# A change to a kernel

A Trainium2 kernel in Tile. Each change is traced through the code before it is run; then its result is given, and at the end why.

## The inputs

From the reference program:

~~~python
D_MODEL = 1024
BATCH = 1
SEQ = 512
DEPTH = 1
CHUNK = 64
D_MIX = D_MODEL
GDN_HEADS = 4
GDN_HEAD_DIM = 128
GDN_WIDTH = GDN_HEADS * GDN_HEAD_DIM
SC_WIDTH = D_MIX - GDN_WIDTH
SC_GROUPS = 8
GDN_CONV = 4
SC_CONV = 3
D_FF = -(-8 * D_MODEL // (3 * 256)) * 256
RMS_EPS = 1e-6
L2_EPS = 1e-6
Q_OFF = 0
K_OFF = GDN_WIDTH
V_OFF = 2 * GDN_WIDTH
Z_OFF = 3 * GDN_WIDTH
A_OFF = 4 * GDN_WIDTH
BETA_OFF = A_OFF + GDN_HEADS
SCB_OFF = BETA_OFF + GDN_HEADS
SCC_OFF = SCB_OFF + SC_WIDTH
SCH_OFF = SCC_OFF + SC_WIDTH
D_IN = SCH_OFF + SC_WIDTH
SSM_D_INNER = D_MODEL
SSM_HEAD_DIM = 64
SSM_HEADS = SSM_D_INNER // SSM_HEAD_DIM
SSM_GROUPS = 4
SSM_STATE = 128
SSM_CONV = 4
SSM_CHUNK = 128
SSM_CONV_DIM = SSM_D_INNER + 2 * SSM_GROUPS * SSM_STATE
ATT_D = D_MODEL
ATT_HEAD_DIM = 64
ATT_HEADS = ATT_D // ATT_HEAD_DIM
ATT_BLOCK = 128
IN_SPLITS = (SSM_D_INNER, SSM_CONV_DIM, SSM_HEADS, ATT_D, ATT_D, ATT_D, ATT_HEADS, ATT_D, D_MODEL, D_MODEL)
_drawn_inputs = setup_inputs
def setup_inputs(seed=0):
    out = dict(first_inputs(seed))
    for name, value in second_inputs(seed + 1).items():
        if name != "x":
            out[name + "_2"] = value
    return out
def setup_inputs(seed=0):
    import zlib
    import numpy as np
    out = dict(_drawn_inputs(seed))
    spreads = {}
    factors = {'norm1_w': 4.298, 'gdn_norm_w': 48.699, 'norm2_w': 35.129, 'conv_b_2': 2.716}
    for name, (base, spread) in spreads.items():
        noise = np.random.default_rng([zlib.crc32(name.encode()), seed]).standard_normal(out[name].shape)
        drawn = base * np.exp(spread * noise) if base else spread * noise
        out[name] = __import__('jax').numpy.asarray(drawn.astype(out[name].dtype))
    for name, factor in factors.items():
        out[name] = (out[name] * factor).astype(out[name].dtype)
    return out
~~~

## The kernel

This version passes the check below. Parts that the changes do not touch are left out, as marked.

~~~python
import collections
import heapq
import concourse.bass as bass
from concourse import mybir
from concourse._compat import with_exitstack
F32 = mybir.dt.float32
F32R = mybir.dt.float32r
AF = mybir.ActivationFunctionType
ALU = mybir.AluOpType
AX = mybir.AxisListType
ADD, SUB, MUL, MAX = ALU.add, ALU.subtract, ALU.mult, ALU.max
P = 128
S = 512
D = 1024
KT = D // P
NT = S // P
EPS = 1e-6
GH = 4
SH = 16
CAPS = {"raw": 2, "hi": 3, "lo": 3, "pg": 69, "x4": 3, "sk": 4, "ps": 8}
TAP = None
class Op:
    __slots__ = ("eng", "fn", "dur", "tail", "prio", "deps", "succ", "nd", "ready", "allocs", "touch", "start", "end",
                 "func", "nbytes", "what", "idx")
class Program:
    LAT = {"PE": 200.0, "DVE": 150.0, "ACT": 160.0, "POOL": 120.0, "SP": 960.0}
    NEAR, FAR = 300, 2500
    WINDOW = ("pg", "ps")
    ANY = ("Copy", "Identity", "Square", "Abs")
    def __init__(self, nc, caps):
        self.nc = nc
        self.caps = caps
        self.ops = []
        self.acc = {}
        self.tiles = {}
        self.ntouch = {}
        self.keep = {}
        self.cls = {}
        self.shift = 0
        self.page_cls = ("m", 0)
    def reg(self, t, tag, cls=None, keep=0):
        if tag == "pg":
            cls, keep = self.page_cls
        self.tiles[t.name] = tag
        self.keep[t.name] = keep
        self.cls[t.name] = (tag, cls)
        return t
    @staticmethod
    def region(ap):
        shp = ap.tensor.shape
        f = 1
        for d in list(shp)[1:]:
            f *= d
        p0, f0 = divmod(ap.offset, f)
        f1 = f0 + 1
        for st, n in list(ap.ap)[1:]:
            f1 += st * (n - 1)
        return p0, p0 + ap.shape[0], f0, f1
    def cost(self, eng, m, args, kw, out, ins):
        n = 1
        for d in list(out.shape)[1:]:
            n *= d
        ptr = sum(93.0 for a in ins[1:] if a.shape[-1] == 1 and len(a.shape) == 2)
        psum = any(bass.MemoryType.PSUM in str(a.space) for a in ins + [out])
        if eng == "PE":
            if m == "transpose":
                return 109.0
            w = 1
            for d in list(ins[0].shape)[1:]:
                w *= d
            if ins[0].dtype == F32R:
                return max(n * 0.4217, w * 0.836, 20.0)
            return 2 * max(n * 0.836, w * 0.836, 25.0)
        if eng == "ACT":
            return n * 0.833 + (51 if psum else 94) + ptr + (93 if kw.get("accum_out") is not None else 0)
        if eng == "DVE":
            if m == "tensor_reduce":
                n = 1
                for d in list(ins[0].shape)[1:]:
                    n *= d
            if m == "reciprocal":
                return n * 6.25 + 68
            half = m in ("tensor_copy", "tensor_scalar", "memset") and not psum
            return n * (0.52 if half else 1.042) + 68 + (61 if ptr and m != "tensor_tensor" else 0)
        if eng == "POOL":
            if kw.get("op") == ALU.pow:
                return 180.0 * n + 60
            if m == "tensor_tensor":
                return 2.25 * n + 73
            return (0.78 if m == "memset" else 1.1) * n + 75
        return 60.0
    def record(self, eng, target, m, args, kw):
        aps, outs, ins = [], [], []
        args = [a[:] if type(a).__name__ == "Tile" else a for a in args]
        kw = {k: (a[:] if type(a).__name__ == "Tile" else a) for k, a in kw.items()}
        first = True
        for k, a in [(None, a) for a in args] + list(kw.items()):
            if type(a).__name__ != "AP":
                continue
            if k in ("out", "accum_out") or (k is None and first and "out" not in kw):
                outs.append(a)
                first = False
            else:
                ins.append(a)
        op = Op()
        i = len(self.ops)
        op.eng, op.func, op.tail, op.nbytes = eng, None, 0.0, 0
        if m == "dma_start":
            op.eng = "SP"
            target = self.nc.sync
            b = 4
            for d in outs[0].shape:
                b *= d
            op.nbytes = b
        op.dur = self.cost(op.eng, m, args, kw, outs[0], ins)
        if op.eng == "ACT":
            f = str(args[2]).split(".")[-1]
            op.func = None if f in self.ANY else f
        op.fn = lambda: getattr(target, m)(*args, **kw)
        op.prio = i + self.shift
        op.what = m + ' ' + outs[0].tensor.name
        op.deps, op.succ, op.allocs, op.touch = {}, [], [], []
        for a, w in [(a, True) for a in outs] + [(a, False) for a in ins]:
            name = a.tensor.name
            if name not in self.tiles:
                continue
            tag = self.tiles[name]
            if name not in self.ntouch:
                assert w, name
                self.ntouch[name] = 0
                if tag in self.caps:
                    op.allocs.append((tag, self.cls[name], self.keep[name]))
            if name not in op.touch:
                op.touch.append(name)
                self.ntouch[name] += 1
            p0, p1, f0, f1 = (0, 1 << 20, 0, 1 << 20) if tag in ("ps", "dram") else self.region(a)
            wr, rd = self.acc.setdefault(name, ([], []))
            for q0, q1, g0, g1, j in wr if not w else wr + rd:
                if q0 < p1 and p0 < q1 and g0 < f1 and f0 < g1 and j != i:
                    op.deps[j] = 1
            if w:
                wr[:] = [r for r in wr if not (p0 <= r[0] and r[1] <= p1 and f0 <= r[2] and r[3] <= f1)]
                rd[:] = [r for r in rd if not (p0 <= r[0] and r[1] <= p1 and f0 <= r[2] and r[3] <= f1)]
                wr.append((p0, p1, f0, f1, i))
            else:
                rd.append((p0, p1, f0, f1, i))
        self.ops.append(op)
    def engine(self, eng, target):
        prog = self
        class Rec:
            def __getattr__(self, m):
                return lambda *args, **kw: prog.record(eng, target, m, args, kw)
        return Rec()
    def order(self):
        ops = self.ops
        for i, op in enumerate(ops):
            op.nd = len(op.deps)
            op.ready = 0.0
            for j in op.deps:
                ops[j].succ.append(i)
        engs = ("PE", "DVE", "ACT", "POOL", "SP")
        free = {e: 0.0 for e in engs}
        fut = {e: [] for e in engs}
        avail = {e: [] for e in engs}
        used = {t: 0 for t in self.caps}
        line = {}
        for i, op in enumerate(ops):
            for t, c, _ in op.allocs:
                line.setdefault(c, collections.deque()).append(i)
        events = {t: [] for t in self.caps}
        blocked = {t: [] for t in self.caps}
        cnt = dict(self.ntouch)
        tend = {}
        ring = bw = 0.0
        low, far, done = 0, [], [False] * len(ops)
        func = None
        out = []
        for i, op in enumerate(ops):
            if op.nd == 0:
                heapq.heappush(fut[op.eng], (0.0, i))
        while len(out) < len(ops):
            best = None
            for e in engs:
                t = free[e]
                while fut[e] and fut[e][0][0] <= t:
                    _, i = heapq.heappop(fut[e])
                    heapq.heappush(avail[e], (ops[i].prio, i))
                if avail[e]:
                    s = t
                elif fut[e]:
                    s = fut[e][0][0]
                else:
                    continue
                if best is None or s < best[0]:
                    best = (s, e)
            if best is None:
                live = {}
                for n, t in self.tiles.items():
                    if t in ("pg", "ps") and 0 < cnt.get(n, 0) < self.ntouch.get(n, 0):
                        k = (t, n.split("_")[0])
                        live[k] = live.get(k, 0) + 1
                print(live)
                for t in blocked:
                    for i in blocked[t][:3]:
                        print(t, i, ops[i].eng, ops[i].what)
                raise RuntimeError("no slots")
            s, e = best
            while fut[e] and fut[e][0][0] <= s:
                _, i = heapq.heappop(fut[e])
                heapq.heappush(avail[e], (ops[i].prio, i))
            _, i = heapq.heappop(avail[e])
            op = ops[i]
            if any(t in self.WINDOW for t, _, _ in op.allocs):
                lim = i - (self.NEAR if e == "SP" else self.FAR)
                if lim > low:
                    heapq.heappush(far, (lim, i))
                    continue
            wait = None
            for t, c, keep in op.allocs:
                while events[t] and events[t][0] <= s:
                    heapq.heappop(events[t])
                    used[t] -= 1
                if line[c][0] != i or used[t] + keep >= self.caps[t]:
                    wait = t, line[c][0] == i
                    break
            if wait is not None:
                t, mine = wait
                if events[t] and mine:
                    heapq.heappush(fut[e], (events[t][0], i))
                else:
                    blocked[t].append(i)
                continue
            for t, c, _ in op.allocs:
                used[t] += 1
                line[c].popleft()
                for j in blocked[t]:
                    heapq.heappush(fut[ops[j].eng], (max(ops[j].ready, s), j))
                blocked[t] = []
            op.start = s
            d = op.dur
            if e == "ACT" and op.func is not None and op.func != func:
                d += 1283.0
                func = op.func
            free[e] = s + d
            end = s + d
            if e == "SP":
                ring = max(ring, s + 60.0) + 475.0
                bw = max(bw, ring + 625.0) + op.nbytes / 360.0
                end = bw
            op.end = end
            out.append(op)
            done[i] = True
            while low < len(ops) and done[low]:
                low += 1
            while far and far[0][0] <= low:
                _, j = heapq.heappop(far)
                heapq.heappush(fut[ops[j].eng], (max(ops[j].ready, s), j))
            for n in op.touch:
                cnt[n] -= 1
                tend[n] = max(tend.get(n, 0.0), end + self.LAT[e])
                if cnt[n] == 0:
                    t = self.tiles[n]
                    if t in events:
                        heapq.heappush(events[t], tend[n])
                        for j in blocked[t]:
                            heapq.heappush(fut[ops[j].eng], (max(ops[j].ready, tend[n]), j))
                        blocked[t] = []
            for j in op.succ:
                o = ops[j]
                lat = 0.0 if o.eng == e and e != "SP" else self.LAT[e] + (60.0 if o.eng == "PE" else 0.0)
                o.ready = max(o.ready, end + lat)
                o.nd -= 1
                if o.nd == 0:
                    heapq.heappush(fut[o.eng], (o.ready, j))
        self.length = max(op.end for op in ops)
        return out
@with_exitstack
def hybrid_kernel(
    ctx, tc,
    x, c, w_ada, b_ada, norm1_w, w_in, conv_qkv_w, A_log, dt_bias, gdn_norm_w, conv_short_w,
    w_out, norm2_w, w_gate, w_up, w_down, norm_f_w, pre_norm_g_2, w_in_2, conv_w_2, conv_b_2,
    dt_bias_2, a_log_2, d_skip_2, ssm_norm_g_2, fgate_b_2, w_branch_ssm_2, w_branch_att_2,
    w_out_2, post_norm_g_2, out,
):
    nc = tc.nc
    caps = dict(CAPS)
    prog = Program(nc, caps)
    V, A, G = prog.engine("DVE", nc.vector), prog.engine("ACT", nc.scalar), prog.engine("POOL", nc.gpsimd)
    T, Q = prog.engine("PE", nc.tensor), prog.engine("SP", nc.sync)
    tt, stt, tsc = V.tensor_tensor, V.scalar_tensor_tensor, V.tensor_scalar
    def pool(name, bufs, **kw):
        return ctx.enter_context(tc.tile_pool(name=name, bufs=bufs, **kw))
    cp = pool("cp", 1)
    sms = pool("sms", 2)
    pools = {t: pool(t, n) for t, n in CAPS.items() if t != "ps"}
    psp = pool("psp", CAPS["ps"], space=bass.MemoryType.PSUM)
    drp = pool("drp", 1, space=bass.MemoryType.DRAM)
    uid = [0]
    def nm(s):
        uid[0] += 1
        return f"{s}_{uid[0]}"
    def tagged(tag, s, shape, dtype=F32):
        return prog.reg(pools[tag].tile(list(shape), dtype, tag=tag, name=nm(s)), tag)
    def pg(s, dtype=F32, shape=(P, S)):
        return tagged("pg", s, shape, dtype)
    def x4(s, shape, dtype=F32):
        return tagged("x4", s, shape, dtype)
    def const(s, shape, dtype=F32):
        return prog.reg(cp.tile(list(shape), dtype, tag=s, name=s), "const")
    def small(s, shape, dtype=F32):
        if s in ("fs", "Pt", "adaacc", "jk1", "jk2"):
            return tagged("sk", s, shape, dtype)
        caps["s_" + s] = 2
        return prog.reg(sms.tile(list(shape), dtype, tag="s_" + s, name=nm(s)), "s_" + s)
    def dram(s, shape):
        return prog.reg(drp.tile(list(shape), F32, tag=s, name=s), "dram")
    def psg(keep=3):
        return prog.reg(psp.tile([P, S], F32, tag="ps", name=nm("ps")), "ps", "g" if keep else "m", keep)
    def psm():
        return psg(0)
    def act(o, i, func, **kw):
        return A.activation(o, i, func, **kw)
    def mm(o, lhsT, rhs, start=True, stop=True):
        T.matmul(o, lhsT, rhs, start=start, stop=stop)
    def tr(o, i):
        n = i.shape[0]
        T.transpose(o, i, ident[:n, :n])
    def tap(name, ap):
        if TAP is not None:
            TAP(Q, nc, name, ap)
    ident = const("ident", [P, P])
    ones = const("ones", [P, P])
# ... lines 333 to 353 left out
    where = {}
    def stage(name, ap, rows, which):
        nonlocal n1, n2
        if which == 1:
            Q.dma_start(st1[n1:n1 + rows, :], ap)
            where[name] = (1, n1, rows)
            n1 += rows
        else:
            Q.dma_start(st2[n2:n2 + rows, :], ap)
            where[name] = (2, n2, rows)
            n2 += rows
    stage("c", c.rearrange("a (k p) -> (a k) p", p=P), 8, 1)
    stage("b_ada", b_ada.rearrange("a (k p) -> (a k) p", p=P), 48, 1)
# ... lines 367 to 377 left out
    colt = [const("col1", [P, P]), const("col2", [P, P])]
    for which, (st, n) in enumerate(((st1, n1), (st2, n2))):
        p_ = psm()
        tr(p_[:, :n], st[:n, :])
        act(colt[which][:, :n], p_[:, :n], AF.Copy)
    for k, (w_, o_, r_) in where.items():
        cols[k] = colt[w_ - 1][:, o_:o_ + r_]
    cact = const("cact", [P, KT])
    act(cact, cols["c"], AF.Silu)
    bsc1 = const("bsc1", [P, 16])
    tsc(bsc1[:, 0:8], cols["b_ada"][:, 8:16], 1.0, None, ADD)
    tsc(bsc1[:, 8:16], cols["b_ada"][:, 32:40], 1.0, None, ADD)
    def bcast_load(name, ap, n):
        t_ = const(name, [P, n])
        Q.dma_start(t_, ap.to_broadcast([P, n]))
        return t_
    dtb_b = bcast_load("dtb_b", dt_bias, GH)
    alog_b = bcast_load("alog_b", A_log, GH)
    dsk_b = bcast_load("dsk_b", d_skip_2, SH)
    def split_into(hi, lo, src32):
        act(hi, src32, AF.Copy)
        tt(lo, src32, hi, op=SUB)
    def wview(w):
        return w[0].rearrange("(k p) n -> p k n", p=P)
    def load_raw(wv, k0, nk, c0):
        raw = tagged("raw", "raw", (P, 8, 256))
        Q.dma_start(raw[:, :nk, :], wv[:, k0:k0 + nk, c0:c0 + 256])
        return raw
    def hilo(shape):
        hi = tagged("hi", "hi", shape, F32R)
        lo = tagged("lo", "lo", shape, F32R)
        return hi, lo
    def load_n(wv, k0, nk, c0):
        raw = load_raw(wv, k0, nk, c0)
        r_ = []
        for j in range(2):
            hi, lo = hilo((P, 8, P))
            split_into(hi[:, :nk], lo[:, :nk], raw[:, :nk, j * P:(j + 1) * P])
            r_.append((hi, lo))
        return r_
    def load_k(wv, c0):
        raw = load_raw(wv, 0, KT, c0)
        r_ = []
        for a in range(2):
            hi, lo = hilo((P, 4, 256))
            split_into(hi, lo, raw[:, 4 * a:4 * a + 4, :])
            r_.append((hi, lo))
        return r_
    def gemm_T(ps, blk, acts, ks, t0=0, tn=S):
        hi, lo = blk
        n = len(ks)
        for i, (wk, ak) in enumerate(ks):
            ah, al = acts[ak]
            mm(ps[:, :tn], hi[:, wk, :], ah[:, t0:t0 + tn], start=(i == 0), stop=False)
            mm(ps[:, :tn], hi[:, wk, :], al[:, t0:t0 + tn], start=False, stop=False)
            mm(ps[:, :tn], lo[:, wk, :], ah[:, t0:t0 + tn], start=False, stop=(i == n - 1))
    def gemm_tok(ps, blk, t, acts, ks):
        for k in ks:
            hi, lo = blk[k // 4]
            ah, al = acts[k]
            ts_ = slice(t * P, (t + 1) * P)
            mm(ps, ah[:, ts_], hi[:, k % 4, :], start=(k == 0), stop=False)
            mm(ps, ah[:, ts_], lo[:, k % 4, :], start=False, stop=False)
            mm(ps, al[:, ts_], hi[:, k % 4, :], start=False, stop=(k == KT - 1))
    K8 = [(k, k) for k in range(KT)]
    def pair(s):
        return pg(s + "h", F32R), pg(s + "l", F32R)
    def rstd_cols(name, ss, n, scale):
        m_ = small(name + "m", [P, n])
        tsc(m_, ss, scale, EPS, MUL, ADD)
        r_ = small(name + "r", [P, n])
        G.tensor_tensor(r_, m_, mhalf[:, :n], op=ALU.pow)
        return r_
    def bcast_cols(ps, col, n, t0=0):
        for t in range(n):
            mm(ps[:, t * P:(t + 1) * P], col[:, t0 + t:t0 + t + 1].to_broadcast([P, P]), ident)
    def softplus(name, o, xin, shape):
        def sm(s):
            return pg(name + s)[:shape[0], :shape[1]] if shape[1] > 64 else small(name + s, shape)
        e = sm("e")
        act(e, xin, AF.Abs)
        act(e, e, AF.Exp, scale=-1.0)
        d_ = sm("d")
        tsc(d_, e, 2.0, None, ADD)
        V.reciprocal(d_, d_)
        tt(e, e, d_, op=MUL)
        s2 = sm("q")
        tt(s2, e, e, op=MUL)
        tsc(d_, s2, 1.0 / 15.0, None, MUL)
        for k in range(6, 0, -1):
            stt(d_, d_, 1.0 / (2 * k + 1), s2, op0=ADD, op1=MUL)
        stt(d_, d_, 1.0, e, op0=ADD, op1=MUL)
        tsc(d_, d_, 2.0, None, MUL)
        stt(o, xin, 0.0, d_, op0=MAX, op1=ADD)
    wav = wview(w_ada)
    def ada_acc(parts):
        raw = tagged("raw", "rawa", (P, 8, 256))
        for i, c0 in enumerate(parts):
            Q.dma_start(raw[:, :, i * P:(i + 1) * P], wav[:, :, c0:c0 + P])
        acc = small("adaacc", [P, 256])
        tsc(acc, raw[:, 0, :], cact[:, 0:1], None, MUL)
        for k in range(1, KT):
            stt(acc, raw[:, k, :], cact[:, k:k + 1], acc, op0=MUL, op1=ADD)
        p_ = psm()
        for i in range(2):
            mm(p_[:, i:i + 1], acc[:, i * P:(i + 1) * P], ones[:, 0:1])
        return p_
    sh = {k: const("sh" + k, [P, KT]) for k in ("1", "2")}
    scl = {k: const("sc" + k, [P, KT]) for k in ("1", "2")}
    gate = {k: const("ga" + k, [P, KT]) for k in ("1", "2")}
    def ada_shift_scale(which, j):
        off = 0 if which == "1" else 3 * D
        bo = 0 if which == "1" else 24
        p_ = ada_acc((off + j * P, off + D + j * P))
        tt(sh[which][:, j:j + 1], p_[:, 0:1], cols["b_ada"][:, bo + j:bo + j + 1], op=ADD)
        o1 = 0 if which == "1" else 8
        stt(scl[which][:, j:j + 1], p_[:, 1:2], bsc1[:, o1 + j:o1 + j + 1],
            cols["norm" + which][:, j:j + 1], op0=ADD, op1=MUL)
    def ada_gate(which, j2):
        off = 2 * D if which == "1" else 5 * D
        bo = 16 if which == "1" else 40
        p_ = ada_acc((off + j2 * 256, off + j2 * 256 + P))
        tt(gate[which][:, 2 * j2:2 * j2 + 2], p_[:, 0:2], cols["b_ada"][:, bo + 2 * j2:bo + 2 * j2 + 2], op=ADD)
    ada_rest = [lambda j=j: ada_gate("1", j) for j in range(4)]
    ada_rest += [lambda j=j: ada_shift_scale("2", j) for j in range(8)]
    ada_rest += [lambda j=j: ada_gate("2", j) for j in range(4)]
    def ada_next(n):
        for _ in range(n):
            if ada_rest:
                ada_rest.pop(0)()
    ssx = small("ssx", [P, 8])
    for t in range(NT):
        for h in range(2):
            jk = pg("jk")
            act(jk, xt[t][h], AF.Square, accum_out=ssx[:, 2 * t + h:2 * t + h + 1])
    ssx4 = small("ssx4", [P, 4])
    sv = ssx[:].rearrange("p (t h) -> p t h", h=2)
    tt(ssx4, sv[:, :, 0], sv[:, :, 1], op=ADD)
    r1 = rstd_cols("r1", ssx4, 4, 1.0 / D)
    Rp = psm()
    bcast_cols(Rp, r1, NT)
    R1 = pg("R1")
    act(R1, Rp, AF.Copy)
    xT = []
    for k in range(KT):
        p_ = psm()
        for t in range(NT):
            tr(p_[:, t * P:(t + 1) * P], xt[t][k // 4][:, (k % 4) * P:(k % 4 + 1) * P])
        o_ = pg("xT")
        act(o_, p_, AF.Copy)
        xT.append(o_)
    xTd = [dram(f"xTd{k}", [P, S]) for k in range(KT)]
    wiv = wview(w_in)
    h1 = []
    NG0 = 6
    g0 = [psg(0) for _ in range(NG0)]
    for k in range(KT):
        ada_shift_scale("1", k)
        tmp = pg("tmp")
        stt(tmp, xT[k], scl["1"][:, k:k + 1], R1, op0=MUL, op1=MUL)
        hh, hl = pair("h1")
        act(hh, tmp, AF.Identity, bias=sh["1"][:, k:k + 1])
        stt(hl, tmp, sh["1"][:, k:k + 1], hh, op0=ADD, op1=SUB)
        h1.append((hh, hl))
        raw = tagged("raw", "raw0", (P, NG0 * P))
        wh, wl = hilo((P, NG0 * P))
        Q.dma_start(raw, wiv[:, k, 0:NG0 * P])
        split_into(wh, wl, raw)
        for j in range(NG0):
            w_ = wh[:, j * P:(j + 1) * P]
            mm(g0[j], w_, hh, start=(k == 0), stop=False)
            mm(g0[j], w_, hl, start=False, stop=False)
            mm(g0[j], wl[:, j * P:(j + 1) * P], hh, start=False, stop=(k == KT - 1))
    def conv4(ps, wcols, bias, func_out):
        acc = pg("cv")
        if bias is None:
            act(acc, ps, AF.Identity, scale=wcols[3])
        else:
            act(acc, ps, AF.Identity, scale=wcols[3], bias=bias)
        for j in range(1, 4):
            stt(acc[:, j:], ps[:, :S - j], wcols[3 - j], acc[:, j:], op0=MUL, op1=ADD)
        act(func_out, acc, AF.Silu)
    def qkvcols(i):
        return [cols["cqkv"][:, j * 12 + i:j * 12 + i + 1] for j in range(4)]
    qT, kT, vT = [], [], []
    def qkv_tile(i, ps):
        o_ = pg("qkv")
        conv4(ps, qkvcols(i), None, o_)
        (qT if i < 4 else kT if i < 8 else vT).append(o_)
    for k in range(KT):
        Q.dma_start(xTd[k], xT[k])
    for j in range(NG0):
        qkv_tile(j, g0[j])
    blk = load_n(wiv, 0, 8, 6 * P)
    for j in range(2):
        p_ = psg()
# ... lines 574 to 582 left out
    for k in range(KT):
        if k:
            mm(pab[:8], wab[:, k, 0:8], h1[k][1], start=False, stop=False)
        mm(pab[:40], wab[:, k, :], h1[k][0], start=(k == 0), stop=(k == KT - 1))
        if k == 0:
            mm(pab[:8], wab[:, k, 0:8], h1[k][1], start=False, stop=False)
    sab = pg("sab")
    act(sab[:40], pab[:40], AF.Copy)
# ... lines 591 to 613 left out
    gg = const("gg", [P, NT, GH])
    stt(gg, spa[:].rearrange("p (t n) -> p t n", n=4), -1.0, eA[:].unsqueeze(1).to_broadcast([P, NT, GH]),
        op0=MUL, op1=MUL)
    bet = small("bet", [P, 16])
    bet3 = bet[:].rearrange("p (t n) -> p t n", n=4)
    act(bet3, ab[:, :, 4:8], AF.Exp, scale=-1.0)
    tsc(bet, bet, 1.0, None, ADD)
    V.reciprocal(bet, bet)
    gg2 = gg[:].rearrange("p t n -> p (t n)")
# ... lines 623 to 628 left out
    def bc(ap, n):
        return ap.unsqueeze(2).to_broadcast([P, ap.shape[1], n])
# ... lines 631 to 634 left out
        p_ = psm()
# ... lines 636 to 643 left out
    for cc in range(NT):
        p_ = psm()
        for h in range(GH):
            tr(p_[:, h * P:(h + 1) * P], kT[h][:, cc * P:(cc + 1) * P])
        for h in range(GH):
            jk = small("jk1", [P, P])
            act(jk, p_[:, h * P:(h + 1) * P], AF.Square, accum_out=ssk[:, cc * 4 + h:cc * 4 + h + 1])
        p3 = p_[:].rearrange("p (h d) -> p h d", d=P)
# ... lines 652 to 657 left out
    ske = small("ske", [P, 16])
    tsc(ske, ssk, EPS, None, ADD)
    isk = small("isk", [P, 16])
    G.tensor_tensor(isk, ske, mhalf, op=ALU.pow)
# ... lines 662 to 669 left out
        p_ = psm()
# ... lines 671 to 681 left out
    qe = small("qe", [P, 16])
    tsc(qe, pq[:, :16], EPS, None, ADD)
    fq = const("fq", [P, 16])
    G.tensor_tensor(fq, qe, mhalf, op=ALU.pow)
    tsc(fq, fq, float(P) ** -0.5, None, MUL)
    fq2 = const("fq2", [P, 16])
    stt(fq2, fq, 1.0 / P, fq, op0=MUL, op1=MUL)
    Nc, AT = [], []
    for cc in range(NT):
# ... lines 691 to 693 left out
        for h2 in range(2):
# ... lines 695 to 700 left out
            for hh in range(2):
                h = 2 * h2 + hh
                stt(n_[:, h, :], p4[:, hh, 0, :], bb[:, cc, h:h + 1], dec[cc][:, h, :], op0=MUL, op1=MUL)
            tt(a_[:, 2 * h2:2 * h2 + 2, :], p4[:, :, 1, :], dec[cc][:, 2 * h2:2 * h2 + 2, :], op=MUL)
        Nc.append(n_)
        AT.append(a_)
    X1 = x4("X1", (P, 32, 32))
    G.memset(X1, 0.0)
    for cc in range(NT):
        for b in range(4):
            q_ = slice(32 * b, 32 * b + 32)
            V.tensor_copy(X1[q_, :, cc * 4:(cc + 1) * 4],
                          Nc[cc][q_, :, q_].rearrange("p h i -> p i h"))
    X2 = x4("X2", (P, 32, 32))
    V.transpose(X2[:].rearrange("p a b -> p (a b)"), X1[:].rearrange("p a b -> p (a b)"))
    X3 = x4("X3", (P, 32, 32))
    X3f = X3[:].rearrange("p a b -> p (a b)")
    G.memset(X3, 0.0)
    G.memset(X3f[:, 0:1024:33], 1.0)
    for s in range(31):
        r_ = 31 - s
        tmp = small("fs", [P, 256])
        t3 = tmp[:, :r_ * (s + 1)].rearrange("p (a b) -> p a b", b=s + 1)
        tt(t3, X2[:, s + 1:, s:s + 1].to_broadcast([P, r_, s + 1]),
           X3[:, s:s + 1, 0:s + 1].to_broadcast([P, r_, s + 1]), op=MUL)
        tt(X3[:, s + 1:, 0:s + 1], X3[:, s + 1:, 0:s + 1], t3, op=SUB)
    X4 = x4("X4", (P, 32, 32))
    V.transpose(X4[:].rearrange("p a b -> p (a b)"), X3f)
    X5 = x4("X5", (P, 32, 32))
    V.transpose(X5[:], X3[:].rearrange("p i j -> p j i"))
    Uc, Tc = [], []
# ... lines 732 to 741 left out
    for cc in range(NT):
        n_, t_, u_ = Nc[cc], Tc[cc], Uc[cc]
        for a0, w in ((0, 32), (64, 32), (0, 64)):
# ... lines 745 to 747 left out
            p3 = p_[:].rearrange("p (h i) -> p h i", h=GH)
            s_ = small("Pt", [P, GH, 64])
            for h in range(GH):
                mm(p3[b_, h, :w], n_[a_, h, b_], t_[a_, h, a_])
# ... lines 752 to 754 left out
            for h in range(GH):
                mm(p3[a_, h, 0:w], s_[b_, h, :w], u_[b_, h, b_])
            tsc(u_[a_, :, b_], p3[a_, :, 0:w], -1.0, None, MUL)
            if w == 32:
                if a0 == 0:
                    V.memset(t_[a_, :, b_], 0.0)
                for h in range(GH):
                    mm(p3[b_, h, 64:64 + w], u_[b_, h, b_], s_[b_, h, :w])
                tsc(t_[b_, :, a_], p3[b_, :, 64:64 + w], -1.0, None, MUL)
    tap("U1", Uc[1][:].rearrange("p a b -> p (a b)"))
    Sst = [None] * GH
# ... lines 766 to 768 left out
    for cc in range(NT):
# ... lines 770 to 778 left out
        for h in range(GH):
            hs = slice(h * P, (h + 1) * P)
            mm(pv[:, hs], Uc[cc][:, h, :], vs[cc][:, h, :], start=True, stop=(cc == 0))
            if cc > 0:
                mm(pv[:, hs], wT[:, h, :], Sst[h], start=False, stop=True)
        vn = pg("vn", shape=(P, GH, P))
        tt(vn, pv[:].rearrange("p (h d) -> p h d", d=P), bc(bb[:, cc, :], P), op=MUL)
# ... lines 786 to 797 left out
        if 0 < cc < NT - 1:
            for h in range(GH):
                stt(Sst[h], Sst[h], eG[:, 2, cc, h:h + 1], pS[:, h * P:(h + 1) * P], op0=MUL, op1=ADD)
        pA = psm()
        for h in range(GH):
            mm(pA[:, h * P:(h + 1) * P], AT[cc][:, h, :], vn[:, h, :])
        o_ = pg("o", shape=(P, GH, P))
        of = o_[:].rearrange("p a b -> p (a b)")
# ... lines 806 to 810 left out
        for h in range(GH):
            jk = small("jk1", [P, P])
            act(jk, o_[:, h, :], AF.Square, accum_out=sso[:, cc * 4 + h:cc * 4 + h + 1])
        c4 = slice(cc * 4, cc * 4 + 4)
        m_ = small("om", [P, 4])
        tt(m_, sso[:, c4], fq2[:, c4], op=MUL)
        tsc(m_, m_, EPS, None, ADD)
        r_ = small("orr", [P, 4])
        G.tensor_tensor(r_, m_, mhalf[:, :4], op=ALU.pow)
# ... lines 820 to 822 left out
    tap("osc3", osc[3][:].rearrange("p a b -> p (a b)"))
    prog.page_cls = ("f", 8)
    zs = []
    for b_ in range(2):
# ... lines 827 to 835 left out
    for h in range(GH):
        p_ = psm()
        for cc in range(NT):
            tr(p_[:, cc * P:(cc + 1) * P], osc[cc][:, h, :])
        y32 = pg("y32")
        stt(y32, p_, cols["gdnw"][:, 0:1], zs[h], op0=MUL, op1=MUL)
        yh, yl = pair("y")
        split_into(yh, yl, y32)
        y1[h] = (yh, yl)
    SB, SC_, SHH = 2056, 2056 + 512, 2056 + 1024
    for b_ in range(2):
# ... lines 847 to 857 left out
        for j in range(2):
# ... lines 859 to 863 left out
            tt(t_, p_, scc[j], op=MUL)
            acc = pg("sca")
            tsc(acc, t_, wc[2], None, MUL)
            for jj in (1, 2):
                stt(acc[:, jj:], t_[:, :S - jj], wc[2 - jj], acc[:, jj:], op0=MUL, op1=ADD)
            scc[j] = acc
        blk = load_n(wiv, 0, 8, SB + b_ * 256)
        ada_next(1)
        for j in range(2):
# ... lines 873 to 878 left out
            y1[4 + 2 * b_ + j] = (yh, yl)
    prog.page_cls = ("m", 0)
    wov = wview(w_out)
    KY = [(k, k) for k in (4, 5, 6, 7, 0, 1, 2, 3)]
    x1 = [None] * KT
    HB = S // 2
    def x1_part(j, ps, t0, tn, accs):
        x_ = x1[j][:, t0:t0 + tn]
        stt(x_, ps[:, :tn], gate["1"][:, j:j + 1], x_, op0=MUL, op1=ADD)
        for t_ in range(t0, t0 + tn, HB):
            hv = t_ // HB
            if accs[hv] is None:
                accs[hv] = pg("nacc")
                act(accs[hv][:, :HB], x1[j][:, t_:t_ + HB], AF.Square)
            else:
                sq = pg("nsq")
                act(sq[:, :HB], x1[j][:, t_:t_ + HB], AF.Square)
                tt(accs[hv][:, :HB], accs[hv][:, :HB], sq[:, :HB], op=ADD)
# ... lines 897 to 909 left out
    for hv in range(2):
# ... lines 911 to 915 left out
        p_ = psm()
# ... lines 917 to 923 left out
        for k in range(KT):
            tmp = pg("tmp")
            stt(tmp[:, :HB], x1[k][:, t0:t0 + HB], scl["2"][:, k:k + 1], R2[:, :HB], op0=MUL, op1=MUL)
            act(h2[k][0][:, t0:t0 + HB], tmp[:, :HB], AF.Identity, bias=sh["2"][:, k:k + 1])
            stt(h2[k][1][:, t0:t0 + HB], tmp[:, :HB], sh["2"][:, k:k + 1], h2[k][0][:, t0:t0 + HB],
                op0=ADD, op1=SUB)
    tap("x1_0", x1[0])
# ... lines 931 to 936 left out
    x2w = []
    for part, (b0, b1) in enumerate(((0, 4), (4, 8), (8, 11))):
        ff = []
        for b_ in range(b0, b1):
            bg = load_n(wgv, 0, 8, b_ * 256)
            if part == 0 and b_ >= 1:
                ada_next(1)
            bu = load_n(wuv, 0, 8, b_ * 256)
            pgt = [psg() for _ in range(2)]
            pup = [psg() for _ in range(2)]
            if b_ == 0:
                for t0 in (0, HB):
                    for j in range(2):
                        gemm_T(pgt[j][:, t0:t0 + HB], bg[j], h2, K8, t0=t0, tn=HB)
            else:
                for j in range(2):
                    gemm_T(pgt[j], bg[j], h2, K8)
# ... lines 954 to 964 left out
        for b_ in range(4):
            blk = load_n(wdv, 2 * b0, nk, b_ * 256)
            for j in range(2):
                n = 2 * b_ + j
                p_ = psg()
                gemm_T(p_, blk[j], ff, [(i, i) for i in range(nk)])
                stt(x1[n], p_, gate["2"][:, n:n + 1], x1[n], op0=MUL, op1=ADD)
                if part == 2:
                    x2[n] = x1[n]
# ... lines 974 to 976 left out
                    u32 = pg("u32")
                    tsc(u32, w_, cols["pren"][:, n:n + 1], None, MUL)
                    split_into(uh, ul, u32)
                    u2[n] = (uh, ul)
# ... lines 981 to 984 left out
                    if n == 0:
                        s1a, s2a = q1, q2
                    else:
                        G.tensor_tensor(s1a, s1a, q1, op=ADD)
                        G.tensor_tensor(s2a, s2a, q2, op=ADD)
    tap("x2w_0", x2w[0])
    p_ = psm()
# ... lines 992 to 1010 left out
    OZ, OX, ODT, OQ, OK_, OV, OF, OZA, OGS, OGA = 0, 1024, 3072, 3088, 4112, 5136, 6160, 6176, 7200, 8224
    ztok = [[pg("z") for _ in range(2)] for _ in range(NT)]
    for nb in range(4):
        blk = load_k(w2v, OZ + nb * 256)
        ps4 = [psg()[:, :256] for _ in range(NT)]
        if nb == 0:
            for k in range(KT):
                for t in range(NT):
                    gemm_tok(ps4[t], blk, t, u2, [k])
        else:
            for t in range(NT):
                gemm_tok(ps4[t], blk, t, u2, range(KT))
# ... lines 1023 to 1097 left out
    p_ = psm()
# ... lines 1099 to 1107 left out
    def cw2cols(i):
        return [cols["cw2"][:, j * 16 + i:j * 16 + i + 1] for j in range(4)]
    BT, CT = [], []
    Btok = []
    def xbc_block(i0):
        blk = load_n(w2v, 0, 8, OX + i0 * P)
        r_ = []
        for j in range(2):
            p_ = psg()
            gemm_T(p_, blk[j], h3, K8)
            o_ = pg("xbc")
            conv4(p_, cw2cols(i0 + j), cols["cb2"][:, i0 + j:i0 + j + 1], o_)
            r_.append(o_)
        return r_
    BT += xbc_block(8) + xbc_block(10)
    for cc in range(NT):
        p_ = psm()
# ... lines 1125 to 1198 left out
        p_ = psm()
# ... lines 1200 to 1203 left out
        act(yh, p_, AF.Copy, scale=gcol)
        stt(yl, p_, gcol, yh, op0=MUL, op1=SUB)
        ys.append((yh, yl))
    prog.page_cls = ("f", 12)
    ya2 = []
    mg = [None] * KT
    wsv, wbv = wview(w_branch_ssm_2), wview(w_branch_att_2)
    def sig_block(off):
        blk = load_n(w2v, 0, 8, off)
        r_ = []
        for j in range(2):
            p_ = psg()
            gemm_T(p_, blk[j], h3, K8)
            o_ = pg("sig")
            act(o_, p_, AF.Sigmoid)
            r_.append(o_)
        return r_
    def attention(q):
        bq = load_n(w2v, 0, 8, OQ + q * 256)
        QS, KS = [], []
# ... lines 1224 to 1260 left out
        prog.page_cls = ("m", 0)
        for j in range(2):
            oT = pg("oT")
            for e in range(2):
# ... lines 1265 to 1288 left out
                PT = []
# ... lines 1290 to 1322 left out
        prog.page_cls = ("f", 12)
# ... lines 1324 to 1381 left out
_INS = ['x', 'c', 'w_ada', 'b_ada', 'norm1_w', 'w_in', 'conv_qkv_w', 'A_log', 'dt_bias', 'gdn_norm_w',
# ... lines 1383 to 1385 left out
_OUTS = [((1, 512, 1024), 'float32')]
def kernel(**inputs):
# ... lines 1388 to 1394 left out
    for name in _INS:
        a = _np.ascontiguousarray(inputs[name])
        arrays[f"in_{name}_dram"] = a
        args.append(nc.dram_tensor(f"in_{name}_dram", a.shape, _mybir.dt.from_np(a.dtype), kind="ExternalInput").ap())
    for i, (shape, dtype) in enumerate(_OUTS):
        dt = _mybir.dt.from_np(_np.dtype(dtype))
        args.append(nc.dram_tensor(f"out_{i}_dram", shape, dt, kind="ExternalOutput").ap())
# ... lines 1402 to 1407 left out
~~~

## The check

Each version is built for the chip and then run in the instruction-level simulator with its race detector on. The run must end, and the outputs must be finite and agree with the reference within bounds. A version can fail by a data race, a semaphore race, a deadlock, NaN or inf, wrong values, a read of memory that it has not written, or a refusal by the build. The simulator fills memory that was never written with NaN and refuses most reads of bytes that still belong to an earlier tile. Tile gives a tile its slot at its first write; tiles of one tag take their slots in the order in which the code first writes them, while other ready work may be reordered; a deadlock over slots is found when the kernel is built.

## Change 1, to the kernel above

~~~diff
--- before.py
+++ after.py
@@ -17,7 +17,7 @@
 EPS = 1e-6
 GH = 4
 SH = 16
-CAPS = {"raw": 2, "hi": 3, "lo": 3, "pg": 69, "x4": 3, "sk": 4, "ps": 8}
+CAPS = {"raw": 2, "hi": 3, "lo": 3, "pg": 68, "x4": 3, "sk": 4, "ac": 2, "ps": 8}
 TAP = None
 class Op:
     __slots__ = ("eng", "fn", "dur", "tail", "prio", "deps", "succ", "nd", "ready", "allocs", "touch", "start", "end",
@@ -205,6 +205,7 @@
                         print(t, i, ops[i].eng, ops[i].what)
                 raise RuntimeError("no slots")
             s, e = best
+            free[e] = s
             while fut[e] and fut[e][0][0] <= s:
                 _, i = heapq.heappop(fut[e])
                 heapq.heappush(avail[e], (ops[i].prio, i))
@@ -237,6 +238,14 @@
                     heapq.heappush(fut[ops[j].eng], (max(ops[j].ready, s), j))
                 blocked[t] = []
             op.start = s
+            if s < getattr(self, 'cur', 0): print('back', s, self.cur, e, op.what)
+            self.cur = s
+            lv = getattr(self,'lv',None)
+            if lv is None: lv = self.lv = {}
+            for n in op.touch:
+                if self.tiles[n]=='pg': lv[n]=lv.get(n,self.ntouch[n])-1
+            live=sum(1 for n in lv if lv[n]>0)
+            if live>used['pg'] and not getattr(self,'bad',0): print('MISM',live,used['pg'],s,i,op.what,op.allocs); self.bad=1
             d = op.dur
             if e == "ACT" and op.func is not None and op.func != func:
                 d += 1283.0
@@ -308,7 +317,7 @@
     def const(s, shape, dtype=F32):
         return prog.reg(cp.tile(list(shape), dtype, tag=s, name=s), "const")
     def small(s, shape, dtype=F32):
-        if s in ("fs", "Pt", "adaacc", "jk1", "jk2"):
+        if s in ("fs", "Pt", "jk1", "jk2"):
             return tagged("sk", s, shape, dtype)
         caps["s_" + s] = 2
         return prog.reg(sms.tile(list(shape), dtype, tag="s_" + s, name=nm(s)), "s_" + s)
@@ -470,14 +479,22 @@
         tsc(d_, d_, 2.0, None, MUL)
         stt(o, xin, 0.0, d_, op0=MAX, op1=ADD)
     wav = wview(w_ada)
-    def ada_acc(parts):
-        raw = tagged("raw", "rawa", (P, 8, 256))
-        for i, c0 in enumerate(parts):
-            Q.dma_start(raw[:, :, i * P:(i + 1) * P], wav[:, :, c0:c0 + P])
-        acc = small("adaacc", [P, 256])
-        tsc(acc, raw[:, 0, :], cact[:, 0:1], None, MUL)
-        for k in range(1, KT):
-            stt(acc, raw[:, k, :], cact[:, k:k + 1], acc, op0=MUL, op1=ADD)
+    wavs = w_ada[0].rearrange("(k p) (s n) -> p k s n", p=P, n=D)
+    def ada_acc(c0, step):
+        acc = tagged("ac", "acc", (P, 256))
+        a3 = acc[:].rearrange("p (s n) -> p s n", s=2)
+        for k2 in range(0, KT, 2):
+            raw = pg("rawa", shape=(P, 2, 2, P))
+            for i in range(2):
+                if step == P:
+                    Q.dma_start(raw[:, i], wav[:, k2 + i, c0:c0 + 256].rearrange("p (s n) -> p s n", s=2))
+                else:
+                    Q.dma_start(raw[:, i], wavs[:, k2 + i, c0 // D:c0 // D + 2, c0 % D:c0 % D + P])
+            for i in range(2):
+                if k2 + i == 0:
+                    tsc(a3, raw[:, i], cact[:, 0:1], None, MUL)
+                else:
+                    stt(a3, raw[:, i], cact[:, k2 + i:k2 + i + 1], a3, op0=MUL, op1=ADD)
         p_ = psm()
         for i in range(2):
             mm(p_[:, i:i + 1], acc[:, i * P:(i + 1) * P], ones[:, 0:1])
@@ -488,7 +505,7 @@
     def ada_shift_scale(which, j):
         off = 0 if which == "1" else 3 * D
         bo = 0 if which == "1" else 24
-        p_ = ada_acc((off + j * P, off + D + j * P))
+        p_ = ada_acc(off + j * P, D)
         tt(sh[which][:, j:j + 1], p_[:, 0:1], cols["b_ada"][:, bo + j:bo + j + 1], op=ADD)
         o1 = 0 if which == "1" else 8
         stt(scl[which][:, j:j + 1], p_[:, 1:2], bsc1[:, o1 + j:o1 + j + 1],
@@ -496,15 +513,18 @@
     def ada_gate(which, j2):
         off = 2 * D if which == "1" else 5 * D
         bo = 16 if which == "1" else 40
-        p_ = ada_acc((off + j2 * 256, off + j2 * 256 + P))
+        p_ = ada_acc(off + j2 * 256, P)
         tt(gate[which][:, 2 * j2:2 * j2 + 2], p_[:, 0:2], cols["b_ada"][:, bo + 2 * j2:bo + 2 * j2 + 2], op=ADD)
     ada_rest = [lambda j=j: ada_gate("1", j) for j in range(4)]
     ada_rest += [lambda j=j: ada_shift_scale("2", j) for j in range(8)]
     ada_rest += [lambda j=j: ada_gate("2", j) for j in range(4)]
     def ada_next(n):
+        keep = prog.page_cls
+        prog.page_cls = ("a", 10)
         for _ in range(n):
             if ada_rest:
                 ada_rest.pop(0)()
+        prog.page_cls = keep
     ssx = small("ssx", [P, 8])
     for t in range(NT):
         for h in range(2):
~~~

### Trace

1. The diff in order.
 - `CAPS`: `pg` 69 to 68, new tag `ac` with 2 slots.
 - `order()`: `free[e] = s` after the pick; then a block of prints that uses `self.cur`, `self.lv`, `self.bad`.
 - `small`: `"adaacc"` leaves the `sk` list.
 - `ada_acc(c0, step)`: the weight block moves from one `raw` tile of (P, 8, 256) to four `pg` pages of (P, 2, 2, P). The accumulator is an `ac` tile, and `wavs` is a new DRAM view.
 - `ada_shift_scale` and `ada_gate` pass `(off + j * P, D)` and `(off + j2 * 256, P)`.
 - `ada_next` sets `page_cls = ("a", 10)` and restores it.

2. Space. A page is 512 fp32, 2048 bytes per partition; one fewer frees 2048. Each `ac` tile is 256 fp32, 1024 bytes, and two take 2048. The other tags keep their largest shapes: `raw` is still (P, 8, 256) in `load_raw`, and `sk` is still [P, 256] through `fs` and `Pt`. The net change is 0 bytes. The `rawa` page holds 2*2*128 = 512 fp32, exactly a page. Closed.

3. Does the `ac` pool exist, and does the scheduler know it? `pools = {t: pool(t, n) for t, n in CAPS.items() if t != "ps"}` makes it. `caps = dict(CAPS)` gives `used`, `events` and `blocked` an `ac` key before `order()` runs. `reg` gives class `("ac", None)` with keep 0, and `line.setdefault` builds its queue. Closed.

4. Column arithmetic. `w_ada[0]` has 6*1024 = 6144 columns, so `wavs` has s = 6.
 - Shift/scale "1", j = 0: c0 = 0, slices s 0:2, columns 0:128; this loads 0..127 and 1024..1151. The old parts were 0 and D, the same.
 - j = 7: c0 = 896, s 0:2, columns 896:1024; the slice ends at the axis end.
 - "2", j = 3: c0 = 3072+384 = 3456, so s 3:5, columns 384:512, which equals 3D+384 and 4D+384.
 - Gate "1", j2 = 3: c0 = 2048+768 = 2816, 256 contiguous columns to 3072; the old parts were 2816 and 2944.
 - Gate "2", j2 = 3: 5120+768 = 5888 to 6144, the last column.
 `step == P` tells 128 from 1024, so the branches cannot be confused. All match.

5. Row arithmetic and the fold. k2 runs 0, 2, 4, 6 and i 0, 1, so `k2 + i` covers 0..7 in order. At 0, `tsc(a3, raw[:, i], cact[:, 0:1], None, MUL)` writes all 256 columns of `acc`; trips 1..7 add with `cact[:, k2 + i:k2 + i + 1]`. The order of additions per element is that of the old loop. `a3` splits 256 as 2 x 128, so s = 0 is `acc[:, 0:128]` and s = 1 is `acc[:, 128:256]`, as the two `mm` calls read. Values are unchanged.

6. Operands. Source and destination of each DMA are [128, 2, 128] fp32, with the partition in dim 0 and later dims inside a row. The destination `raw[:, i]` names each element once. The innermost run is at least 128 fp32, 512 bytes. VectorE takes fp32 SBUF inputs and a [P, 1] scalar; the two SBUF inputs `raw` and `a3` both start at partition 0, so they share a quadrant. No operand is in PSUM. Legal.

7. Dependencies in `record`. For `raw[:, 1]`, offset 256 gives `divmod(256, 512)` = (0, 256), and f1 = 256+1+128+127 = 512. For i = 0 the region is 0..256. Thus the two DMAs do not depend on each other, and each fold op depends on its own DMA. `a3` covers 0..256, so the fold chains and the `mm` reads depend on the last write. Can the page be read before its second half lands? The k2+i = 1 read overlaps only the second DMA's region, which is recorded as its predecessor; Tile places the semaphores. Nothing is read unwritten. Closed.

8. `free[e] = s`. Here `s` is the engine's free time or its earliest future time, never less than `free[e]`. If the popped op is blocked, the engine's clock stays at `s`, where before it could fall back for the ops already moved into `avail`. Later pushes use `max(ready, s)`, or an event time beyond `s`, so each retry advances. Could this emit an allocation too early? `used[t]` still drops only by an event pushed when `cnt[n] == 0`, that is after every access to that tile has been emitted. The emitted order therefore never needs a slot that a later instruction frees. No endless retry and no new unsafe order.

9. The prints. `Program` has no `__slots__`; `Op` gains no attribute. `lv` starts at `ntouch - 1` and only feeds a count. No scheduling variable is altered. This slows the build a little and changes nothing else.

10. Can the first phase jam? `ada_shift_scale("1", k)` is called directly with class `("m", 0)`. Per k the page line is four `rawa`, then `tmp`, then two `h1` pages. Even at k = 7, xT (8), R1, h1 (16) and a few `rawa` and `tmp` pages stay well below 68, as far as printed tiles tell. PSUM: at k >= 1 the six `g0` tiles leave two banks for the `psm()` of `ada_acc`, as before. Two `ac` slots drain by the two `mm` calls, whose bank is obtainable. Closed.

11. Can class `a` starve? An `a` page waits while `used + 10 >= 68`, so it needs at most 57 live. Class `m` may run ahead and fill 68. The first consumer of `gate["1"]` is `x1_part`: by then the live set is y1 (16), x1 (8), perhaps h1 (16) and temporaries, about 40 plus a few. GDN pages do not need the gate, so they drain. The `a` line moves before `x1_part` must. Its `WINDOW` limit of 300 for SP only delays ops ahead of `low`.

12. The same for `gate["2"]` in part 0 of the MLP. Live: x1 (8), h2 (16), ff hi/lo for 8 tiles (16), about 40. Could part 1's ff add 16 and pass 57 while the gate waits? Part 0's down-projection `psg()` tiles are held until their `stt` reads `gate["2"]`, and `psg` with keep 3 stops at `used + 3 >= 8`, five banks. The later gate/up `psg` tiles queue behind them in the same line, so run-ahead stops there. The ada `psm()` has keep 0 and stands earlier in its own line, with a bank left. No cycle is found.

13. One page fewer overall. The heaviest stretches (dec, Tc, Uc and attention) are partly left out, so the peak in pages cannot be formed. A stretch that needed exactly 69 would end in `RuntimeError("no slots")`. The printed `f` classes hold back 8 or 12 pages for `m`, which gives slack, but greedy run-ahead with a different order could still fill it. This remains possible, not shown.

14. Weighing. No wrong column, unwritten byte, illegal operand or space overrun was found. The riskiest new access is the fold's read of `raw[:, i]` from shared pages; it is closed by the region record of step 7. The only open fault is a slot deadlock at build time through `pg` at 68 and the reserve of class `a`; steps 11 and 12 argue against it where the lines are printed. The forecast is that the version passes, with deadlock the main alternative.

Verdict before the run: it passes the check (chance of passing: 79 in 100).

### Result

The version deadlocked.

~~~text
DeadlockException: Deadlock detected!
Tile rawa_517_637 (needed by I-2406, InstDMACopy from kernel.py::119) is waiting for a slot of tag 'pg' of pool 'pg' (bufs=68); all of that tag's slots are held by rawa_100_213, rawa_101_214, rawa_110_223, rawa_111_224, rawa_112_225, rawa_113_226, rawa_122_235, rawa_123_236, rawa_124_237, rawa_125_238, rawa_134_247, rawa_135_248, rawa_136_249, rawa_137_250, rawa_421_541, rawa_422_542, rawa_423_543, rawa_424_544, rawa_427_547, rawa_428_548, rawa_429_549, rawa_430_550, rawa_442_562, rawa_443_563, rawa_444_564, rawa_445_565, rawa_448_568, rawa_449_569, rawa_450_570, rawa_451_571, rawa_479_599, ra [cut]
If the tiles on a line above must be live at the same time, raise bufs= for their tag or give some of them another tag.
  line 1422, in kernel: with _tile.TileContext(nc) as tc:
~~~

## Trying a fix

The message has a DMA (I-2406) that needs a page for `rawa_517`, while `rawa` pages from `rawa_100` to at least `rawa_479` hold slots; the list is cut. `record` puts a tile's allocation only on its first recorded op, the `i = 0` DMA. The `i = 1` DMA writes elements 256..512, disjoint from 0..256, so it gets no dependency and no `allocs`. `order()` can emit it while its partner waits, past `used`, `line`, keep and `WINDOW`. Tile, however, gives the page at that write. Pages half loaded then fill 68 uncounted. The two column DMAs of the old `ada_acc` had overlapping bounding regions, so they were ordered; the new `raw[:, i]` set the fault off. Every later access must follow the allocating op. Mending `record` also covers other counted tiles written in pieces, such as `n_` and `h2`.

~~~diff
--- before.py
+++ after.py
@@ -36,4 +36,5 @@
         self.ntouch = {}
         self.keep = {}
+        self.first = {}
         self.cls = {}
         self.shift = 0
@@ -131,4 +132,7 @@
                 if tag in self.caps:
                     op.allocs.append((tag, self.cls[name], self.keep[name]))
+                    self.first[name] = i
+            if self.first.get(name, i) != i:
+                op.deps[self.first[name]] = 1
             if name not in op.touch:
                 op.touch.append(name)
~~~

Each later access now has the allocating op as a predecessor, so no page is taken before `order()` counts it, and the emitted order is feasible one instruction at a time. The new edges point only to earlier indices, so they form no cycle, and no space or value changes. They do shift the modelled order: 68 pages and the reserve of 10 could still end in `no slots` in a stretch left out. That is the main remaining risk. Chance of passing: 77 in 100.

The patched version passed the check.

The run confirms that one added edge per later access is enough with `pg` still at 68; it does not test the patched version on a chip. The patch cures the fault, though its model waits for the first DMA's end plus 960, where emission after the claim suffices, and gives up that modelled overlap. That `n_` and `h2` are counted tiles rests on left-out lines. The debugging prints remain to be removed.

## Why change 1 failed

What decides is that the op that claims a slot in `order()` has to be the op at which Tile gives it, the tile's first write as emitted. The claim's place comes from `record`, the slot rule from the check's text. Before the change, the second column DMA's region, 128..2048, met the first's, 0..1920. That overlap alone made it a dependent of the claiming DMA.

On a chip. The build stops while the instructions are being ordered, so no program exists and nothing reaches a chip.

The trace in hindsight. Step 7 held the decisive fact, "the two DMAs do not depend on each other", and tested it only for unwritten reads. It never asked which of the two carries `op.allocs`, or whether the other could be emitted first.

Step 8 then claimed that the emitted order never needs a slot that a later instruction frees. That assumed that every live tile is in `used`. Steps 10 to 12 counted pages under the same assumption.

Step 9 dismissed the prints as only feeding a count. `if live>used['pg']` looks for exactly this mismatch.

Step 13's doubt about 68 pages was not the cause: a shortage that `order()` could count would have ended in its `RuntimeError("no slots")`, as step 13 says, but the message is Tile's own `DeadlockException`. The patched version passes with 68 pages and class `("a", 10)` unchanged. The reserve of 10 and the `WINDOW` limit bind only the DMA that carries the claim, so they did not hold back the second halves.

To carry over. Where a kernel's own scheduler ties the slot claim to the first recorded write, and a change splits a tile's fill into writes with disjoint regions, check that the later write still cannot be emitted before the claiming one.
